# A change to a kernel

A Trainium2 kernel in Tile. Each change is traced through the code before it is run; then its result is given, and at the end why.

## The inputs

From the reference program:

~~~python
D_MODEL = 2048
BATCH = 1
SEQ = 256
DEPTH = 1
CHUNK = 64
PLE_DIM = 256
MIX_WIDTH = D_MODEL
SSM_WIDTH = MIX_WIDTH // 2
SSM_GROUP = 16
SSM_GROUPS = SSM_WIDTH // SSM_GROUP
SSM_STATE = 64
SB_WIDTH = MIX_WIDTH - SSM_WIDTH
SB_HEAD_DIM = 128
SB_HEADS = SB_WIDTH // SB_HEAD_DIM
Q_BLOCK = 128
D_FF = ((8 * D_MODEL // 3 + 255) // 256) * 256
EPS = 1e-6
DT_MIN = 1e-3
DT_MAX = 1e-1
LAMBDA_RE_MAX = -1e-4
kernel_name = "hybrid_s5_stickbreaking_macaron_layer"
_drawn_inputs = setup_inputs
def setup_inputs(seed: int = 0) -> dict:
    key = jax.random.key(seed)
    ks = iter(jax.random.split(key, 40))
    D, F = D_MODEL, D_FF
    G, H, P = SSM_GROUPS, SSM_GROUP, SSM_STATE
    def nrm(shape, scale):
        return scale * jax.random.normal(next(ks), shape, jnp.float32)
    def gain(n):
        return 1.0 + nrm((DEPTH, n), 0.02)
    n_idx = jnp.arange(P, dtype=jnp.float32)
    return {
        "x": nrm((BATCH, SEQ, D), 1.0),
        "p": nrm((DEPTH, BATCH, SEQ, PLE_DIM), 1.0),
        "ffn1_norm": gain(D),
        "ffn1_w_gate": nrm((DEPTH, D, F), D ** -0.5),
        "ffn1_w_up": nrm((DEPTH, D, F), D ** -0.5),
        "ffn1_w_down": nrm((DEPTH, F, D), F ** -0.5),
        "mix_norm": gain(D),
        "w_in": nrm((DEPTH, D, SSM_WIDTH + 3 * SB_WIDTH), D ** -0.5),
        "ssm_lambda_re": -0.5 + nrm((DEPTH, G, P), 0.01),
        "ssm_lambda_im": math.pi * jnp.broadcast_to(n_idx, (DEPTH, G, P)) + nrm((DEPTH, G, P), 0.01),
        "ssm_b_re": nrm((DEPTH, G, P, H), (2 * H) ** -0.5),
        "ssm_b_im": nrm((DEPTH, G, P, H), (2 * H) ** -0.5),
        "ssm_c_re": nrm((DEPTH, G, H, P), (2 * P) ** -0.5),
        "ssm_c_im": nrm((DEPTH, G, H, P), (2 * P) ** -0.5),
        "ssm_log_dt": jax.random.uniform(next(ks), (DEPTH, G), jnp.float32, math.log(DT_MIN), math.log(DT_MAX)),
        "ssm_d": nrm((DEPTH, SSM_WIDTH), 1.0),
        "ssm_w_glu": nrm((DEPTH, SSM_WIDTH, SSM_WIDTH), SSM_WIDTH ** -0.5),
        "ssm_b_glu": nrm((DEPTH, SSM_WIDTH), 0.01),
        "q_norm": gain(SB_HEAD_DIM),
        "k_norm": gain(SB_HEAD_DIM),
        "out_norm_ssm": gain(SSM_WIDTH),
        "out_norm_sb": gain(SB_WIDTH),
        "w_out": nrm((DEPTH, MIX_WIDTH, D), MIX_WIDTH ** -0.5),
        "ffn2_norm": gain(D),
        "ffn2_w_gate": nrm((DEPTH, D, F), D ** -0.5),
        "ffn2_w_up": nrm((DEPTH, D, F), D ** -0.5),
        "ffn2_w_down": nrm((DEPTH, F, D), F ** -0.5),
        "ple_norm": gain(D),
        "w_ple_gate": nrm((DEPTH, D, D), D ** -0.5),
        "w_ple_proj": nrm((DEPTH, PLE_DIM, D), PLE_DIM ** -0.5),
        "ple_post_norm": gain(D),
    }
def setup_inputs(seed=0):
    import zlib
    import numpy as np
    out = dict(_drawn_inputs(seed))
    spreads = {}
    factors = {'ffn1_norm': 7.188,
     'mix_norm': 4.053,
     'ssm_lambda_re': 200.0,
     'ssm_b_re': 3.282,
     'ssm_b_im': 3.354,
     'ssm_c_re': 3.289,
     'ssm_c_im': 3.296,
     'ssm_b_glu': 64.0,
     'q_norm': 8.0,
     'k_norm': 8.0,
     'out_norm_ssm': 58.72,
     'out_norm_sb': 51.536,
     'ffn2_norm': 24.95,
     'ple_norm': 64.0,
     'ple_post_norm': 200.0}
    for name, (base, spread) in spreads.items():
        noise = np.random.default_rng([zlib.crc32(name.encode()), seed]).standard_normal(out[name].shape)
        drawn = base * np.exp(spread * noise) if base else spread * noise
        out[name] = jnp.asarray(drawn.astype(out[name].dtype))
    for name, factor in factors.items():
        out[name] = (out[name] * factor).astype(out[name].dtype)
    return out
~~~

## The kernel

This version passes the check below. Parts that the changes do not touch are left out, as marked.

~~~python
import math
from contextlib import ExitStack, contextmanager
import concourse.bass as bass
import concourse.tile as tile
from concourse import mybir
from concourse._compat import with_exitstack
from concourse.masks import make_identity
F32 = mybir.dt.float32
F32R = mybir.dt.float32r
I32 = mybir.dt.int32
AF = mybir.ActivationFunctionType
ALU = mybir.AluOpType
AX = mybir.AxisListType
# ... lines 14 to 23 left out
NB = 512
# ... lines 25 to 28 left out
def layer_kernel(ctx: ExitStack, tc: tile.TileContext, a: dict, shapes: dict, out: bass.AP):
    nc = tc.nc
    _, T, D = shapes["x"]
# ... lines 32 to 38 left out
    TT = T // P
    ND = D // NB
    KD = D // P
    NF = F // NB
    NR = NG // 2
    NC = T // SL
    assert TT == 2 and NP == 64 and HC == 16 and DH == P and NC == 64 and SW == NH * DH
    cpool = ctx.enter_context(tc.tile_pool(name="const", bufs=1))
    smp = ctx.enter_context(tc.tile_pool(name="small", bufs=9))
    wp = ctx.enter_context(tc.tile_pool(name="wts", bufs=4))
    actp = ctx.enter_context(tc.tile_pool(name="act", bufs=1))
    comp = ctx.enter_context(tc.tile_pool(name="com", bufs=1))
# ... lines 51 to 57 left out
    def get(pool, tag, width=1024, bufs=1):
        return pool.tile([P, width], F32, tag=tag, name=uid(tag), bufs=bufs)
    def com(tag):
        return get(comp, tag, *{"sg": (1024, 1), "h": (1024, 2), "sq": (NB, 1), "mid": (2048, 1)}[tag])
# ... lines 62 to 67 left out
    def small(n=8):
        return smp.tile([P, 8], F32, tag="sm", name=uid("sm"))[:, :n]
# ... lines 70 to 78 left out
    def step():
        for g in list(beside):
            if next(g, beside) is beside:
# ... lines 82 to 85 left out
    def put_off(steps, fn, *args):
        def g():
            for _ in range(steps):
                yield
            fn(*args)
        return start(g())
    def pin(ins):
        return tc.keep_in_program_order(ins)
# ... lines 94 to 98 left out
    def make_masks():
        u = com("h")[:, :P]
# ... lines 101 to 106 left out
    def place_x():
        for t in range(TT):
            x = wp.tile([P, ND, NB], F32, tag="raw", name=uid("x"), bufs=5)
            xt[t][:] = [x[:, n, :] for n in range(ND)]
    def fetch_x(rows):
        place_x()
        for n in range(ND):
# ... lines 114 to 116 left out
    scr_x = dramp.tile([T, D], F32, name="scr_x")
# ... lines 118 to 120 left out
    def load_turned(n):
        turned = com("h" if n != 2 else "sg")
# ... lines 123 to 126 left out
    widths = [KD] * 4 + [NH] * 4 + [1] * 2
# ... lines 128 to 133 left out
    def split(hi, lo, src, scale=None, pinned=False):
        if scale is None:
# ... lines 136 to 142 left out
    def split_each(hi, lo, src, scales):
        for j, scale in enumerate(scales):
            nc.scalar.activation(hi[:, j], src[:, j], AF.Copy, scale=scale)
        for j, scale in enumerate(scales):
# ... lines 147 to 150 left out
    def rsqrt_mean(ss, n, width):
        ms = small(width)
        nc.vector.tensor_scalar(ms, ss, 1.0 / n, EPS, op0=ALU.mult, op1=ALU.add)
        r = small(width)
        nc.scalar.activation(r, ms, AF.Sqrt)
        nc.vector.reciprocal(r, r)
        t = small(width)
        nc.vector.tensor_tensor(out=t, in0=r, in1=r, op=ALU.mult)
        nc.vector.tensor_tensor(out=t, in0=t, in1=ms, op=ALU.mult)
        nc.vector.tensor_scalar(t, t, -0.5, 1.5, op0=ALU.mult, op1=ALU.add)
        nc.vector.tensor_tensor(out=r, in0=r, in1=t, op=ALU.mult)
        return r
# ... lines 163 to 184 left out
        ps = aux()
        for _ in range(n):
            pin(nc.tensor.matmul(ps[:, :P], lhsT=ones, rhs=ones, start=True, stop=True))
    def first_quarters(w, xn):
        rest = com("h")
        raws = [wp.tile([P, 4, NB], F32, tag="raw", name=uid("raw"), bufs=5) for _ in range(2)]
# ... lines 191 to 198 left out
        part = halves("n")
        parts = [[wp.tile([P, 2, NB], F32R, tag=s, name=uid(s)) for s in ("whi", "wlo")] for _ in range(2)]
        for j in range(4):
            xj = rest[:, (j - 1) * T : j * T] if j else gains[:, NCOL:]
            xhi, xlo = (u[:, j, :] for u in part)
# ... lines 204 to 214 left out
        xn.parts[0] = part
# ... lines 216 to 218 left out
    def weight_pair():
# ... lines 220 to 222 left out
        return [
            pool.tile([P, 2, NB], F32R, tag=s, name=uid(s), bufs=3 if pool is extra else None) for s in tags
# ... lines 225 to 230 left out
    def weight_split(raw, nk, own=None):
        for h in range(nk // 2):
            if own:
                hi, lo = (own.tile([P, 2, NB], F32R, name=uid(s)) for s in ("whi", "wlo"))
# ... lines 235 to 238 left out
    def weight_halves(w, k0, nk, n0, own=None):
        raw = wp.tile([P, 4, NB], F32, tag="raw", name=uid("raw"), bufs=5)
        src = w[k0 * P : (k0 + nk) * P, n0 : n0 + NB].rearrange("(j p) n -> p j n", p=P)
        nc.sync.dma_start(raw[:, :nk, :], src)
        return weight_split(raw, nk, own)
    def gemm_half(ps, half, ts, start, stop, cols=slice(0, NB)):
        (ahi, alo), (h, hi, lo) = half
        for j in range(2):
            for t in ts:
                lh = ahi[:, 2 * h + j, t * P : (t + 1) * P]
                ll = alo[:, 2 * h + j, t * P : (t + 1) * P]
                nc.tensor.matmul(ps[t], lhsT=lh, rhs=hi[:, j, cols], start=start and j == 0, stop=False)
                nc.tensor.matmul(ps[t], lhsT=ll, rhs=hi[:, j, cols], start=False, stop=False)
        for j in range(2):
            for t in ts:
                lh = ahi[:, 2 * h + j, t * P : (t + 1) * P]
                nc.tensor.matmul(ps[t], lhsT=lh, rhs=lo[:, j, cols], start=False, stop=stop and j == 1)
    def gemm_block(act, w, n0, nkt, first=()):
        ps = [acc(), acc()]
        for k0 in range(0, nkt, 4):
            part = act(k0 // 4)
            quarter = first[k0 // 4] if k0 // 4 < len(first) else weight_halves(w, k0, min(4, nkt - k0), n0)
            for half in list(quarter):
                k = k0 + 2 * half[0]
                gemm_half(ps, (part, half), range(TT), k == 0, k + 2 == nkt)
                if first and half[0] == 0 and k0 + 4 < nkt:
                    act(k0 // 4 + 1)
                step()
        return ps
    def gemm_pair(act, ws, nkt):
        ps = [[acc(), acc()] for _ in ws]
        last = nkt // 4 - 1
        for ks in (range(last - 1), (last - 1,), (last,)):
            for (w, n0), banks in zip(ws, ps):
                for k in ks:
                    part = act(k)
                    for half in list(weight_halves(w, 4 * k, 4, n0)):
                        gemm_half(banks, (part, half), range(TT), k + half[0] == 0, k == last and half[0] == 1)
                        step()
                if last in ks:
                    yield banks
    def gemm_resident(act, w, n0, nkt, own, own_k, parts=1):
        halves = []
        for k0 in range(0, nkt, 4):
            part = act(k0 // 4)
            for half in weight_halves(w, k0, min(4, nkt - k0), n0, own=own if k0 < own_k else None):
                halves.append((part, half))
        for t in range(TT):
            n = parts if t == TT - 1 else 1
            for c in range(n):
                ps = acc()[:, : NB // n]
                for i, half in enumerate(halves):
                    gemm_half({t: ps}, half, (t,), i == 0, i == len(halves) - 1, slice(c * NB // n, (c + 1) * NB // n))
                yield ps
    class Normed:
        def __init__(self, gain, laid=None, kinds="nnnn", late=1):
            self.early = ND - late
# ... lines 296 to 300 left out
            self.ss = [small(ND) for _ in range(TT)]
            self.r = None
        def block(self, n):
            if self.laid:
                ps = self.laid(n)
            elif n < self.early:
                if n % 2 == 0 or self.mid is None:
                    self.mid = com("mid")
# ... lines 309 to 311 left out
                out = com("h")
                for t in range(TT):
                    turn_blocks(mid, xt[t][n], t, 0, 4)
                soon = n >= ND - 2
# ... lines 316 to 334 left out
        def squares(self, n):
            for t in range(TT):
                pin(nc.scalar.activation(com("sq"), xt[t][n], AF.Square, accum_out=self.ss[t][:, n : n + 1]))
            if n == ND - 1:
                s = small(TT)
                for t in range(TT):
                    nc.vector.tensor_reduce(out=s[:, t : t + 1], in_=self.ss[t], axis=AX.X, op=ALU.add)
                self.r = rsqrt_mean(s, D, TT)
# ... lines 343 to 348 left out
    def whole_rows(pool, parts, pinned=False):
        hi, lo = parts
        u = pool.tile([P, 2, NB], F32, tag="sum", name=uid("whole"), bufs=2)
        added = nc.vector.tensor_tensor(
            out=u.rearrange("p j n -> p (j n)"), in0=hi.bitcast(F32).rearrange("p j t -> p (j t)"),
            in1=lo.bitcast(F32).rearrange("p j t -> p (j t)"), op=ALU.add,
        )
        if pinned:
            pin(added)
        return u.rearrange("p j n -> p (j n)").rearrange("p (j x b) -> p j x b", j=4, b=32)
    def sum_forms(pool, u, kind="n"):
        sums = pool.tile([P, 2, NB], F32, tag="sum", name=uid("rows"), bufs=2)
        s = sums.rearrange("p j n -> p (j n)").rearrange("p (z j x b) -> p z j x b", z=4, j=2, b=32)
        (a11, a21), (a12, a22) = ([u[:, k : k + 2, 4 * t : 4 * t + 4] for t in range(TT)] for k in (0, 2))
        for z, (x, y, op) in enumerate((
            (a21, a22, ALU.subtract), (s[:, 0], a11, ALU.subtract),
            (a11, a21, ALU.subtract), (a12, s[:, 1], ALU.add),
        )):
            nc.vector.tensor_tensor(out=s[:, z], in0=x, in1=y, op=op)
        both = halves(kind)
        split(*both, sums.rearrange("p j n -> p (j n)").rearrange("p (z t) -> p z t", z=4))
        return both
    class Seven:
        def __init__(self, act, sums, ws, pool, turns):
            self.act, self.sums, self.ws, self.pool, self.turns = act, sums, ws, pool, turns
            self.banks = {}
            self.begun = set()
        def bank(self, z):
            if z not in self.banks:
                if z in (1, 2, 4, 5):
                    self.banks[z] = acc()
                else:
                    double = aux()
                    for i, zz in enumerate((6, 7) if z in (6, 7) else (3, 8)):
                        self.banks[zz] = double[:, i * NB : (i + 1) * NB]
                    self.banks[6.7 if z in (6, 7) else 3.8] = double
            return self.banks[z]
        def begin(self, z):
            fresh = z not in self.begun
            self.begun.add(z)
            return fresh
        def product(self, z, left, src, final):
            self.multiply(z, left, self.prepare(src), final)
        def prepare(self, src):
            hi, lo = weight_pair()
            self.last = split(hi, lo, src)
            return hi, lo
        def multiply(self, z, left, parts, final):
            hi, lo = parts
            ps = self.bank(z)
            begin = self.begin(z)
            lh, ll = left
            for j in range(2):
                nc.tensor.matmul(ps, lhsT=lh[j], rhs=hi[:, j], start=begin and j == 0, stop=False)
# ... lines 403 to 406 left out
            t = self.pool.tile([P, 2, NB], F32, tag="sum", name=uid("sum"), bufs=2)
            nc.vector.tensor_tensor(out=t, in0=x, in1=y, op=ALU.add)
            return t
        def load(self, kb):
            raws = []
            for w, n0 in self.ws:
                raw = wp.tile([P, 4, NB], F32, tag="raw", name=uid("raw"), bufs=5)
                nc.sync.dma_start(
                    raw, w[4 * kb * P : 4 * (kb + 1) * P, n0 : n0 + NB].rearrange("(j p) n -> p j n", p=P)
# ... lines 416 to 418 left out
        def lefts(self, kb):
            parts, sums = self.act(kb), self.sums(kb)
# ... lines 421 to 425 left out
        def single(self, kb, one, six, seven):
            b11, b21, b12, b22 = self.load(kb)
            whole, summed = self.lefts(kb)
            final = shared
# ... lines 430 to 437 left out
            nc.scalar.copy(one, self.bank(1))
            self.banks[6] = self.bank(1)
# ... lines 440 to 445 left out
            copied, rest = self.last
            with tc.issue_after(rest):
                added = nc.vector.tensor_tensor(out=six, in0=self.bank(6), in1=one, op=ALU.add)
            with tc.issue_after(copied), tc.issue_after(added.ins):
                parts = self.prepare(b12)
            self.banks[7] = self.bank(1)
            self.multiply(7, summed(2), parts, final)
            put_off(0, nc.vector.tensor_tensor, seven, self.bank(7), six, ALU.add)
            step()
        def chunk(self, kb, final=()):
            if ring[0] is None:
                ring[:] = [self.turns, 0]
            b11, b21, b12, b22 = self.load(kb)
            whole, summed = self.lefts(kb)
            t1 = self.add(b11, b12)
            nc.gpsimd.dma_start(b12, b22, accum_op=ALU.add)
            self.product(1, whole(0, 0), b11, final)
            self.product(5, summed(0), t1, final)
            step()
            t2 = self.add(t1, b22)
            self.product(6, summed(1), t2, final)
            t4 = self.add(t2, b21)
            self.product(4, whole(1, 1), t4, final)
            step()
            self.product(2, whole(1, 0), b21, final)
            self.product(3, summed(3), b22, final)
            copied, rest = self.last
            step()
            with tc.issue_after(copied), tc.issue_after(rest):
                self.product(7, summed(2), b12, final)
            step()
        def column(self, side, kbs, final=False):
            zs = ((2, 4), (3, 8))[side]
            w, n0 = self.ws[side]
            for kb in kbs:
                part = self.act(kb)
                for half in list(weight_halves(w, 4 * kb, 4, n0)):
                    end = final and kb == kbs[-1] and half[0] == 1
                    for t in range(TT):
                        ps = self.bank(zs[t])
                        gemm_half({t: ps}, (part, half), (t,), self.begin(zs[t]), end)
                    step()
    shared = (1, 5, 6, 7)
    def ffn(i, xn, nxt, bg=None):
        wg, wu, wd = (a[f"ffn{i}_w_{s}"][0] for s in ("gate", "up", "down"))
# ... lines 491 to 494 left out
        sevens = pools.enter_context(sums_phase(f"sums{i}"))
# ... lines 496 to 498 left out
        turns = sevens
        sums = []
        mids = {}
        def turned(hp, f, hh):
            pair, n_pair = f // 2, min(2, NF - f // 2 * 2) * 4
            if f % 2 == 0:
                mids[pair] = com("mid")[:, : 128 * TT * n_pair].rearrange(
                    "p (q t f b) -> p q t f b", q=4, t=TT, b=32
                )
            for t in range(TT):
                turn_blocks(mids[pair], hh[:, t * NB : (t + 1) * NB], t, f % 2 * 4, 4)
            if f % 2 or f == NF - 1:
                hf = get(hp, f"hT{pair}", T * n_pair)
                turn_quarters(hf, mids[pair], 8)
                hT.append(by_tile(hf, n_pair))
        for f in range(NF):
            for kb, (at, steps) in enumerate(((2, 8), (5, 11))):
                if bg and f == at:
                    put_off(steps, lambda kb: sums.append(sum_forms(sevens, whole_rows(sevens, xn(kb), pinned=True), "h")), kb)
# ... lines 518 to 523 left out
            if f >= early or f in alone:
                sg, hh = com("sg"), com("h")
                gate_cols, up_cols = ([u[:, t * NB : (t + 1) * NB] for t in range(TT)] for u in (sg, hh))
                def opened(s, g=gate_cols, u=up_cols):
                    nc.scalar.copy(g[0], s.bank(1))
                    nc.vector.tensor_tensor(out=u[0], in0=s.bank(6), in1=g[0], op=ALU.add)
                    nc.vector.tensor_tensor(out=u[1], in0=s.bank(7), in1=u[0], op=ALU.add)
                def gated(s, g=gate_cols, u=up_cols, hh=hh):
                    for z, (ps, other) in enumerate(((s.bank(2), g[0]), (s.bank(4), u[1]))):
                        nc.vector.tensor_tensor(out=g[z], in0=ps, in1=other, op=ALU.add)
                        nc.scalar.activation(g[z], g[z], AF.Silu, scale=xn.rs(z))
                    v = hh.rearrange("p (t n) -> p t n", t=TT)
                    nc.vector.tensor_tensor(
                        out=v, in0=s.bank(5).unsqueeze(1).to_broadcast([P, TT, NB]), in1=v, op=ALU.subtract
                    )
                s = Seven(xn, lambda kb: sums[kb], ((wg, f * NB), (wu, f * NB)), sevens, turns)
                if f == 0:
                    sums.append(sum_forms(sevens, whole_rows(sevens, xn(0))))
                    s.column(0, (1,))
                    s.column(1, (1,))
                    s.chunk(0, shared)
                    put_off(0, opened, s)
                    s.column(0, (2,))
                    s.column(1, (2,))
                    s.column(0, (3,), True)
                    sums.append(sum_forms(sevens, whole_rows(sevens, xn(1))))
                elif f in alone:
                    s.single(0, gate_cols[0], *up_cols)
                    s.column(0, (1, 2, 3), True)
                else:
                    s.chunk(0)
                    s.column(0, (2, 3))
                    s.chunk(1, (*shared, 2, 4))
                    put_off(0, opened, s)
                put_off(0, gated, s)
                def ended(s, g=gate_cols, u=up_cols, hh=hh, f=f, hp=hp):
                    nc.vector.tensor_tensor(out=hh, in0=s.banks[3.8], in1=hh, op=ALU.add)
# ... lines 561 to 565 left out
                s.column(1, (1, 2, 3) if f in alone else (2, 3) if f else (3,), True)
# ... lines 567 to 571 left out
            def gate():
# ... lines 573 to 575 left out
            if f == 0:
                warm_up(10)
                first = first_quarters(wg, xn)
            pg = gemm_block(xn, wg, f * NB, KD, first)
            sg = com("sg")
            if f == 0:
                for n in range(ND):
                    put_off(n, load_x, n)
                    put_off(n + 2, xn.squares, n)
                put_off(6, gate)
            else:
                gate()
            pu = gemm_block(xn, wu, f * NB, KD)
            if prep and f == 0:
                start(prep)
            hh = com("h")
# ... lines 592 to 606 left out
        def opened(s, n):
            sg = com("sg")
            one, six = sg[:, :NB], sg[:, NB:]
            nc.scalar.copy(one, s.bank(1))
            nc.vector.tensor_tensor(out=six, in0=s.bank(6), in1=one, op=ALU.add)
            gather(xt[0][n], one, 0.5)
            for t in range(TT):
                gather(xt[t][n + 1], s.bank(5), 0.5)
            gather(xt[0][n + 1], six, -0.5)
            nc.vector.tensor_tensor(out=one, in0=s.bank(7), in1=six, op=ALU.add)
            gather(xt[1][n], one, 0.5)
            gather(xt[1][n + 1], one, -0.5)
# ... lines 619 to 624 left out
        parts, forms = {}, {}
        def kept(kb):
            if kb not in parts:
                if len(parts) == 2:
                    del parts[next(iter(parts))]
                parts[kb] = act(kb)
            return parts[kb]
        def summed(kb):
            if kb not in forms:
                forms[kb] = sum_forms(sevens, rows(kb))
            return forms.pop(kb) if kb == 0 or n else forms[kb]
        for n in range(0, ND, 2):
            def end(side):
                m = n + side
                for t, z in enumerate(((2, 4), (3, 8))[side]):
                    gather(xt[t][m], s.bank(z), 0.5)
                put_off(0 if m == ND - 2 or m == ND - 1 and m < nxt.early else 2, nxt.block, m)
            s = Seven(kept, summed, ((wd, n * NB), (wd, (n + 1) * NB)), sevens, turns)
            plan = plans[n // 2]
            left = sum(kind == "s" for kind, _ in plan)
            for kind, kb in plan:
                final = (kind, kb) == plan[-1]
                if kind == "f":
                    forms[kb] = sum_forms(sevens, rows(kb))
                    continue
                if kind == "s":
                    left -= 1
                    s.chunk(kb, () if left else shared)
                    if not left:
                        put_off(0, opened, s, n)
                    continue
                for side in range(2):
                    s.column(side, (kb,) if kind == "c" else kb[:: 1 - 2 * side], final)
# ... lines 658 to 667 left out
    def s5_prep(pools):
# ... lines 669 to 672 left out
        scratch = get(base, "s5s", 32 * NR)
# ... lines 674 to 677 left out
        par = get(base, "par", 3 * NR)
# ... lines 679 to 759 left out
        cft = get(base, "cft", 2 * P)
        cfv = cft.rearrange("p (e s q i m) -> p s i q m e", e=2, s=SL, q=NQ, i=2)
        for i, v in enumerate((qr, qi)):
# ... lines 763 to 766 left out
        ps = aux()
# ... lines 768 to 784 left out
        rot = get(sub, "rot", 2 * NR * NC).rearrange("p (i r c) -> p i r c", i=2, c=NC)
# ... lines 786 to 788 left out
        while k < NC:
            for r0, r1 in ((0, NR),) if k < NC // 2 else ((0, NR // 2), (NR // 2, NR)):
# ... lines 791 to 793 left out
                for e in (e1r, e1i):
                    tv.append(get(sub, f"t{len(tv)}")[:, : 2 * n * k].rearrange("p (i r c) -> p i r c", i=2, r=n))
# ... lines 796 to 815 left out
        hq = get(base, "hq").rearrange("p (j l c) -> p j l c", j=2, l=8)
        dd = get(base, "dd", 16 * HC)
        nc.sync.dma_start(dd, a["ssm_d_laid"])
        sub = subs.enter_context(phase("laid"))
        vq = get(sub, "vq", 2 * 9 * HC).rearrange("p (i r) -> p i r", i=2)
        nc.gpsimd.memset(vq, 0.0)
        cfs = scr_coef.rearrange("(g s q x) c -> g s q (x c)", g=2, s=SL, q=NQ)
        def load(q):
            bc, bt, coef = get(sub, "bc", 512, 2), get(sub, "bt"), get(sub, "coef")
# ... lines 825 to 831 left out
        def temps(n):
            return [get(sub, f"t{i}")[:, :n] for i in range(2)]
# ... lines 834 to 836 left out
        for q in range(NQ):
# ... lines 838 to 847 left out
            ce = get(sub, "ce", 2 * 8 * (SL + 1) * HC).rearrange("p (i r k h) -> p i k r h", i=2, r=8, k=SL + 1)
# ... lines 849 to 876 left out
            for i, u in enumerate(both):
# ... lines 878 to 882 left out
            m1 = get(sub, "m1")
# ... lines 884 to 912 left out
    def u_block(pool, n, ps, xn):
        us = com("sg")
# ... lines 915 to 917 left out
    def u_turn(pool, n, us):
        ub = get(pool, "ub")
# ... lines 920 to 925 left out
    def u_part(pool, n, ub):
        ua[n] = get(pool, f"ua{n}")
# ... lines 928 to 931 left out
    def s5_main(pool, zpool):
# ... lines 933 to 936 left out
        def load(q, names):
            for n in names:
                ld[q][n] = get(pool, n, 1024, 2 if n == "rot" else 1)
                nc.sync.dma_start(ld[q][n], scr[n][q])
        m3 = get(pool, "m3", NR * 64).rearrange("p (r c) -> p r c", r=NR)
# ... lines 942 to 948 left out
        def decays(q):
            ld[q]["dec"] = get(pool, "dec")
# ... lines 951 to 976 left out
        def forth(q):
            u, ps = st[q]
            ta, tb = (get(pool, "rt", bufs=3) for _ in range(2))
# ... lines 980 to 982 left out
        def scan(q):
# ... lines 984 to 987 left out
            g = get(pool, "rt", bufs=3)
# ... lines 989 to 992 left out
        def back(q):
            u, g = st[q]
            tc_, td, pr = (get(pool, "rt", bufs=3) for _ in range(3))
# ... lines 996 to 1005 left out
        def outputs(q):
# ... lines 1007 to 1017 left out
            for r in range(4):
                even, own, other = (o + (r % 2 * 2 + r // 2) * NC for o in (0, 256, 512))
                inside(2 * r + 1, own, start=True, stop=True)
                through(1, 0, r, 1, other, start=True)
                inside(2 * r, even, start=True)
                through(1, 1, r, 1, other, stop=True)
# ... lines 1024 to 1026 left out
        def fetch(q):
            yo = com("sq")[:, :256]
# ... lines 1029 to 1034 left out
        def gelu(q):
            if q == 0:
                zs.append(com("mid").rearrange("p (r q w) -> p r q w", r=4, q=NQ))
# ... lines 1038 to 1042 left out
        def channels():
            zt.append(get(zpool, "zt", 2048).rearrange("p (s b c) -> p s b c", s=SL, c=NC))
# ... lines 1045 to 1065 left out
    HB = NB // DH
    def qk_block(pool, dst, n, ps, xn, scale):
        qs, sq = com("sg"), com("h")
# ... lines 1069 to 1071 left out
        ss = small(2 * HB)
        nc.vector.tensor_reduce(out=ss, in_=sq.rearrange("p (h d) -> p h d", d=DH), axis=AX.X, op=ALU.add)
        r = rsqrt_mean(ss, DH, 2 * HB)
# ... lines 1075 to 1087 left out
    def qk_scale(pool, dst, n, pt, scale):
        dst[n] = get(pool, f"{'q' if dst is qT else 'k'}{n}")
        copy = nc.scalar.activation(dst[n], pt, AF.Copy, scale=scale)
        if dst is kT and n == 1:
            pin(copy)
    def attn_scores(pool, begins):
# ... lines 1094 to 1100 left out
        def scores(hp):
            n, h0 = hp // 2, (hp % 2) * 2
# ... lines 1103 to 1108 left out
            for j in range(2):
                hs = (h0 + j) * T
# ... lines 1111 to 1119 left out
        def exps(hp):
            ps, sp = st[hp], get(pool, "sp", W, 2)
# ... lines 1122 to 1147 left out
        def weights(hp):
            sbp[hp] = get(pool, f"w{hp}", W)
            nc.scalar.activation(sbp[hp], st[hp][0][:, :W], AF.Exp)
        for hp, b in enumerate(begins):
            for steps, stage in ((0, scores), (2, exps), (4, logs), (5, parts), (7, passes), (9, weights)):
                put_off(b + steps, stage, hp)
    def rms(steps, sq_acc, n):
        res = []
        def sums():
# ... lines 1157 to 1161 left out
            ss = small(TT)
            nc.vector.tensor_copy(ss, ps[:, : 2 * P].rearrange("p (t o) -> p t o", t=2)[:, :, 0])
            res.append(rsqrt_mean(ss, n, TT))
        put_off(steps, sums)
        return res
    def add_square(pool, total, src, first):
        if first:
            nc.scalar.activation(total, src, AF.Square)
        else:
            sq = get(pool, "sqp", T, 6)
            nc.scalar.activation(sq, src, AF.Square)
            nc.gpsimd.tensor_tensor(out=total, in0=total, in1=sq, op=ALU.add)
    def attn_out(pool, n, parts, sq_acc):
        ps = aux()
# ... lines 1176 to 1203 left out
    def glu(pool, zs):
        w = a["ssm_w_glu"][0]
        sq_acc = get(pool, "sqg", T)
        parts = []
        for n in range(SW // NB):
            ps = [acc(), acc()]
            for k0 in range(0, SW // P, 4):
                zhi, zlo = zs[k0 // 4]
                for h, hi, lo in weight_halves(w, k0, 4, n * NB):
                    for part in range(2):
                        for j in range(2):
                            kt = k0 + 2 * h + j
                            for c in range(4):
# ... lines 1217 to 1219 left out
                                if part == 0:
# ... lines 1221 to 1234 left out
            sg, y = com("sg"), com("h")
# ... lines 1236 to 1242 left out
                su = sg.rearrange("p (c s t k) -> p c s t k", c=4, s=SL, t=TT)[:, :, :, t, :]
                zu = zt[0][:, :, 4 * n : 4 * n + 4, t * NC // TT : (t + 1) * NC // TT].rearrange("p s c k -> p c s k")
                yu = y.rearrange("p (c t s k) -> p c s t k", c=4, s=SL, t=TT)[:, :, :, t, :]
                nc.vector.tensor_tensor(out=yu, in0=su, in1=zu, op=ALU.mult)
            split_each(
                hi, lo, y.rearrange("p (c t) -> p c t", t=T), [col("out_norm_ssm", 4 * n + c) for c in range(4)]
            )
            for c in range(4):
                add_square(pool, sq_acc, y[:, c * T : (c + 1) * T], 4 * n + c == 0)
            parts.append((hi, lo))
        return parts, rms(5, sq_acc, SW)
    n1, nm, n2, npl = Normed("ffn1_norm", load_turned), Normed("mix_norm"), Normed("ffn2_norm", kinds="hhnn", late=0), Normed("ple_norm", late=0)
    ffn(1, n1, nm, s5_prep)
    w_in = a["w_in"][0]
    q0, k0, v0 = SW, SW + NH * DH, SW + 2 * NH * DH
    mix, s5p, atp = ExitStack(), ExitStack(), ExitStack()
    mixp = mix.enter_context(phase("mix"))
    pool = s5p.enter_context(phase("s5"))
    s5_main(pool, mixp)
    for n in range(2):
        u_block(pool, n, gemm_block(nm, w_in, n * NB, KD), nm)
    q_scale = small(1)
    nc.vector.tensor_scalar(q_scale, col("q_norm", 0), DH ** -0.5, None, op0=ALU.mult)
    for n in range(2):
        qk_block(mixp, qT, n, gemm_block(nm, w_in, q0 + n * NB, KD), nm, q_scale)
        qk_block(mixp, kT, n, gemm_block(nm, w_in, k0 + n * NB, KD), nm, col("k_norm", 0))
    s5p.close()
    pool = atp.enter_context(phase("attn"))
    zs, ysb = [], []
    sqa = get(pool, "sqa", T)
    put_off(11, glu_in, zs, 0)
    put_off(13, glu_in, zs, 1)
    attn_scores(pool, (6, 7, 16, 19))
    put_off(16, attn_out, pool, 0, ysb, sqa)
    vt = [get(pool, f"v{t}") for t in range(TT)]
    def values(n, ps):
        for t in range(TT):
            pin(nc.scalar.activation(vt[t][:, n * NB : (n + 1) * NB], ps[t], AF.Copy, scale=nm.rs(t)))
    for n in range(2):
        put_off(2, values, n, gemm_block(nm, w_in, v0 + n * NB, KD))
    put_off(12, attn_out, pool, 1, ysb, sqa)
    yss, rss = glu(pool, zs)
    rsb = rms(9, sqa, NH * DH)
    w_out = a["w_out"][0]
    sides = [w_out[side * SW : (side + 1) * SW, :] for side in range(2)]
    both = gemm_pair(lambda k: yss[k], [(sides[0], n * NB) for n in range(2)], SW // P)
    for n, side in ((0, 0), (1, 0), (0, 1), (1, 1), (2, 0), (2, 1), (3, 0), (3, 1)):
        y, r = ((yss, rss), (ysb, rsb))[side]
        ps = next(both) if n < 2 and not side else gemm_block(lambda k: y[k], sides[side], n * NB, SW // P)
        for t in range(TT):
            nc.vector.scalar_tensor_tensor(
                out=xt[t][n], in0=ps[t], scalar=r[0][:, t : t + 1], in1=xt[t][n], op0=ALU.mult, op1=ALU.add
            )
        if side:
            for t in range(TT):
                nc.gpsimd.dma_start(scr_x[t * P : (t + 1) * P, n * NB : (n + 1) * NB], xt[t][n])
            put_off(0 if n == ND - 1 else 2, n2.block, n)
    atp.close()
    mix.close()
    ffn(2, n2, npl)
    fin = ctx.enter_context(phase("ple"))
    pT = [fin.tile([P, PD // P, T], F32R, name=f"pT{i}") for i in range(2)]
    pg = get(fin, "pg", D)
    def fetch_p():
        rows = com("sq")
        nc.sync.dma_start(rows, a["p_turned"])
        split(pT[0], pT[1], rows.rearrange("p (j t) -> p j t", t=T))
    def fetch_gain():
        nc.sync.dma_start(pg, a["ple_post_norm"][0].partition_broadcast(P))
        put_off(5, nc.scalar.activation, pg, pg, AF.Copy, 0.0, -0.5)
    put_off(7, fetch_gain)
    put_off(12, fetch_p)
    ss = [small(ND) for _ in range(TT)]
    es = [get(fin, f"e{n}") for n in range(ND)]
    def ple(n, t, gate, proj):
        sl = slice(t * NB, (t + 1) * NB)
        nc.vector.tensor_tensor(out=gate[:, sl], in0=proj, in1=gate[:, sl], op=ALU.mult)
        nc.scalar.activation(com("sq"), gate[:, sl], AF.Square, accum_out=ss[t][:, n : n + 1])
        nc.vector.tensor_tensor(
            out=es[n][:, sl], in0=gate[:, sl], in1=pg[:, n * NB : (n + 1) * NB], op=ALU.mult
# ... lines 1323 to 1392 stand in the diff
    nc.vector.tensor_reduce(out=early, in_=ss[t][:, : ND - 1], axis=AX.X, op=ALU.add)
    nc.vector.tensor_scalar(early, early, 1.0 / D, EPS, op0=ALU.mult, op1=ALU.add)
    cols = [slice(t * NB + c * W, t * NB + (c + 1) * W) for c in range(2)]
    def es_part(c):
        pin(nc.gpsimd.tensor_tensor(
            out=es[n][:, cols[c]], in0=gate[:, cols[c]], in1=pg[:, n * NB + c * W : n * NB + (c + 1) * W], op=ALU.mult
        ))
    for c, (ahead, total) in enumerate(((early, part), (part, ms))):
        pin(nc.vector.tensor_tensor(out=gate[:, cols[c]], in0=next(projs), in1=gate[:, cols[c]], op=ALU.mult))
        square = small(1)
        pin(nc.vector.scalar_tensor_tensor(
            out=com("sq")[:, :W], in0=gate[:, cols[c]], scalar=1.0, in1=gate[:, cols[c]], op0=ALU.mult, op1=ALU.mult,
            accum_out=square,
        ))
        if c:
            pin(nc.vector.tensor_scalar(total, square, 1.0 / D, ahead, op0=ALU.mult, op1=ALU.add))
        else:
            pin(nc.gpsimd.tensor_scalar(total, square, 1.0 / D, ahead, op0=ALU.mult, op1=ALU.add))
        es_part(c)
    by_pe = 2
    both = aux()
    pin(nc.tensor.matmul(both[:, :NB], lhsT=ident, rhs=xt[t][by_pe], start=True, stop=False, skip_group_check=True))
    for _ in range(10):
        pin(nc.tensor.matmul(
            both[:, NB:], lhsT=ident_r, rhs=pT[0].rearrange("p j t -> p (j t)"), start=True, stop=True,
            skip_group_check=True,
        ))
    both = both[:, :NB]
    pin(nc.scalar.activation(root, ms, AF.Sqrt))
    pin(nc.vector.reciprocal(r, root))
    pin(nc.vector.scalar_tensor_tensor(out=tmp, in0=r, scalar=ms, in1=r, op0=ALU.mult, op1=ALU.mult))
    pin(nc.vector.scalar_tensor_tensor(out=r, in0=tmp, scalar=-3.0, in1=r, op0=ALU.add, op1=ALU.mult))
    diag = own.tile([P, P], F32, name="diag")
    nc.scalar.activation(diag, ident, AF.Copy, scale=r)
    nc.tensor.matmul(
        both, lhsT=diag, rhs=es[by_pe][:, t * NB : (t + 1) * NB], start=False, stop=True, skip_group_check=True
    )
    for n_ in range(ND):
        if n_ != by_pe:
            add(t, n_, r)
    nc.scalar.copy(xt[t][by_pe], both)
    nc.scalar.dma_start(out[0, t * P : (t + 1) * P, by_pe * NB : (by_pe + 1) * NB], xt[t][by_pe])
_INS = ["x", "not_ahead", "ffn1_w_gate", "ffn1_w_up", "ffn1_w_down", "w_in", "ssm_w_glu", "w_out", "ffn2_w_gate", "ffn2_w_up",
        "ffn2_w_down", "w_ple_gate", "w_ple_proj", "ple_post_norm", "turned", "p_turned", "ssm_par",
        "ssm_bc", "ssm_b_turned",
        "ssm_d_laid"]
def steps_order(n):
    import numpy as np
    return np.arange(n).reshape(-1, P // SL, SL).transpose(0, 2, 1).reshape(-1)
def laid_out(inputs):
    import numpy as np
    a = {n: np.asarray(v) for n, v in inputs.items()}
    def turned(v):
        return v.T.reshape(-1, P, v.shape[0]).transpose(1, 0, 2).reshape(P, -1)
    def halves(v):
        v = v.reshape(-1, 2, *v.shape[1:]).copy()
        v[1::2] = v[1::2, ::-1].copy()
        v = v.reshape(-1, 4, 2, *v.shape[1:]).swapaxes(1, 2).reshape(v.shape)
        return np.moveaxis(v, 0, 2).reshape(P, v.shape[0], *v.shape[3:])
    def eights(re, im):
        v = np.stack([halves(re), halves(im)], 2)
        return v.reshape(P, v.shape[1] // 8, -1)
    b = [a[n][0] for n in ("ssm_b_re", "ssm_b_im")]
    c = [a[n][0].transpose(0, 2, 1) for n in ("ssm_c_re", "ssm_c_im")]
    bt = np.stack(b).reshape(2, -1, 8, 2, *b[0].shape[1:]).transpose(3, 5, 1, 0, 2, 4)
    bt = np.repeat(bt.reshape(2, 1, bt.shape[1], -1), SL, 1).reshape(P, -1)
    d = a["ssm_d"][0].reshape(-1, 2, b[0].shape[2]).copy()
    d[1::2] = d[1::2, ::-1].copy()
    dl = np.zeros((4, 2 * d.shape[2], 2, d.shape[0] // 4, d.shape[2]), d.dtype)
    for h in range(d.shape[2]):
        dl[:, h, :, :, h] = d[:, :, h].reshape(-1, 4, 2).transpose(1, 2, 0)
    states = a["ssm_lambda_re"].shape[2]
    order = steps_order(a["x"].shape[1])
    x = a["x"][0][order]
    step = order[:P]
    return {
        "x": x[None],
        "not_ahead": (step[:, None] >= step[None, :]).astype(np.float32),
        "turned": np.concatenate([*(a[n][0].reshape(-1, P).T for n in COLUMNS), turned(x)], 1),
        "p_turned": turned(a["p"][0, 0][order]),
# ... lines 1473 to 1498 left out
~~~

## The check

Each version is built for the chip and then run in the instruction-level simulator with its race detector on. The run must end, and the outputs must be finite and agree with the reference within bounds. A version can fail by a data race, a semaphore race, a deadlock, NaN or inf, wrong values, a read of memory that it has not written, or a refusal by the build. The simulator fills memory that was never written with NaN and refuses most reads of bytes that still belong to an earlier tile. Tile gives a tile its slot at its first write; tiles of one tag take their slots in the order in which the code first writes them, while other ready work may be reordered; a deadlock over slots is found when the kernel is built.

## Change 1, to the kernel above

~~~diff
--- before.py
+++ after.py
@@ -1323,70 +1323,82 @@
         )
     def sigmoid(sg, t, ps):
         return nc.scalar.activation(sg[:, t * NB : (t + 1) * NB], ps, AF.Sigmoid, scale=npl.rs(t))
-    def gate_block(ps):
-        gate = com("h")
-        for t in range(TT):
-            sigmoid(gate, t, ps[t])
-        return gate
     def proj_block(n, gate):
         ps = gemm_block(lambda k: pT, a["w_ple_proj"][0], n * NB, PD // P)
         for t in range(TT):
             ple(n, t, gate, ps[t])
     wg = a["w_ple_gate"][0]
-    g0, g1 = es[2:]
-    h0, h1 = ([g[:, t * NB : (t + 1) * NB] for t in range(TT)] for g in (g0, g1))
-    def opened(s):
+    gates = [es[2], es[3], com("h"), com("h")]
+    def columns(pair):
+        return ([g[:, t * NB : (t + 1) * NB] for t in range(TT)] for g in gates[2 * pair : 2 * pair + 2])
+    def opened(s, pair):
+        h0, h1 = columns(pair)
         nc.scalar.copy(h0[0], s.bank(1))
         nc.vector.tensor_tensor(out=h1[0], in0=s.bank(6), in1=h0[0], op=ALU.add)
         nc.vector.tensor_tensor(out=h1[1], in0=s.bank(7), in1=h1[0], op=ALU.add)
-    def crossed(s):
-        v = g1.rearrange("p (t n) -> p t n", t=TT)
+    def gated(s, pair):
+        h0, h1 = columns(pair)
+        v = gates[2 * pair + 1].rearrange("p (t n) -> p t n", t=TT)
+        nc.vector.tensor_tensor(out=h0[0], in0=s.bank(2), in1=h0[0], op=ALU.add)
+        nc.vector.tensor_tensor(out=h0[1], in0=s.bank(4), in1=h1[1], op=ALU.add)
+        for t in range(TT):
+            sigmoid(gates[2 * pair], t, h0[t])
         nc.vector.tensor_tensor(
             out=v, in0=s.bank(5).unsqueeze(1).to_broadcast([P, TT, NB]), in1=v, op=ALU.subtract
         )
-    def gated(s):
-        for t, (ps, other) in enumerate(((s.bank(2), h0[0]), (s.bank(4), h1[1]))):
-            nc.vector.tensor_tensor(out=h0[t], in0=ps, in1=other, op=ALU.add)
-            sigmoid(g0, t, h0[t])
-        crossed(s)
     with sums_phase("sums3") as sevens:
         forms = {1: sum_forms(sevens, whole_rows(sevens, npl(1)), "h")}
+        def second_form():
+            forms[2] = sum_forms(sevens, whole_rows(sevens, npl(2)), "h")
         s = Seven(npl, forms.get, ((wg, 0), (wg, NB)), sevens, sevens)
         s.column(0, (0,))
         s.column(1, (0,))
         s.chunk(1, shared)
-        put_off(0, opened, s)
+        put_off(0, opened, s, 0)
         s.column(0, (2,))
         s.column(1, (2,))
         s.column(0, (3,), True)
-        put_off(0, gated, s)
+        put_off(0, gated, s, 0)
+        put_off(2, second_form)
         s.column(1, (3,), True)
-        nc.vector.tensor_tensor(out=g1, in0=s.banks[3.8], in1=g1, op=ALU.add)
+        nc.vector.tensor_tensor(out=gates[1], in0=s.banks[3.8], in1=gates[1], op=ALU.add)
         for t in range(TT):
-            sigmoid(g1, t, h1[t])
+            sigmoid(gates[1], t, gates[1][:, t * NB : (t + 1) * NB])
+        s = Seven(npl, forms.get, ((wg, 2 * NB), (wg, 3 * NB)), sevens, sevens)
+        s.chunk(1)
+        s.column(0, (0, 3))
+        s.chunk(2, (*shared, 2, 4))
+        put_off(0, opened, s, 1)
+        put_off(0, gated, s, 1)
     own = ctx.enter_context(phase("own"))
-    proj_block(0, g0)
-    proj_block(1, g1)
-    proj_block(2, gate_block(gemm_block(npl, wg, 2 * NB, KD)))
+    for n in range(ND - 1):
+        proj_block(n, gates[n])
+    gate = gates[n + 1]
     n = ND - 1
-    gate = com("h")
-    gates = gemm_resident(npl, a["w_ple_gate"][0], n * NB, KD, own, KD - 8)
+    last = [(npl(kb), half) for kb in (0, 3) for half in weight_halves(wg, 4 * kb, 4, n * NB, own=own)]
     projs = gemm_resident(lambda k: pT, a["w_ple_proj"][0], n * NB, PD // P, own, PD // P, 2)
+    def last_gate(t):
+        z = (3, 8)[t]
+        for part, half in last:
+            gemm_half({t: s.bank(z)}, (part, half), (t,), s.begin(z), half is last[-1][1])
+        g = gate[:, t * NB : (t + 1) * NB]
+        pin(nc.vector.tensor_tensor(out=g, in0=s.bank(z), in1=g, op=ALU.add))
+        pin(sigmoid(gate, t, g))
     def add(t, n_, r):
         x, g = xt[t][n_], es[n_][:, t * NB : (t + 1) * NB]
         nc.vector.scalar_tensor_tensor(out=x, in0=g, scalar=r, in1=x, op0=ALU.mult, op1=ALU.add)
         nc.sync.dma_start(out[0, t * P : (t + 1) * P, n_ * NB : (n_ + 1) * NB], x)
     t = 0
-    sigmoid(gate, t, next(gates))
+    last_gate(t)
     ple(n, t, gate, next(projs))
-    s = small(1)
-    nc.vector.tensor_reduce(out=s, in_=ss[t], axis=AX.X, op=ALU.add)
-    r = rsqrt_mean(s, D, 1)
+    total = small(1)
+    nc.vector.tensor_reduce(out=total, in_=ss[t], axis=AX.X, op=ALU.add)
+    r = rsqrt_mean(total, D, 1)
     nc.vector.tensor_scalar(r, r, -2.0, None, op0=ALU.mult)
     for n_ in range(ND):
         add(t, n_, r)
     t = 1
-    pin(sigmoid(gate, t, next(gates)))
+    last_gate(t)
     pin(nc.scalar.activation(small(1), ones[:, :1], AF.Sqrt))
     W = NB // 2
     early, part, ms, root, r, tmp = (small(1) for _ in range(6))
~~~

### Trace

1. The diff, hunk by hunk.
   - `gate_block` is removed, with its `com("h")` tile and its two sigmoids.
   - `gates = [es[2], es[3], com("h"), com("h")]` replaces `g0, g1`. `columns(pair)` gives [128, 512] views.
   - `opened`, `gated` take `pair`; `crossed` is folded into `gated`. They touch banks 1, 2, 4, 5, 6, 7.
   - `second_form` adds `forms[2]`: two tiles of tag "sum" in pool `sevens` and one `halves("h")` pair.
   - `put_off(2, second_form)` stands between `s.column(0, (3,), True)` and `s.column(1, (3,), True)`.
   - A second `Seven` for columns 2 and 3: `chunk(1)`, `column(0, (0, 3))`, `chunk(2, ...)`, then two put-off calls.
   - `proj_block` runs in a loop for n = 0, 1, 2, and `gate = gates[n + 1]`.
   - `last` and `last_gate` replace `gemm_resident` for the gate, with banks 3 and 8 of the second `Seven`.
   - `s` for the sum of squares becomes `total`.

2. Algebra of the second `Seven`. Row blocks 1 and 2 go through the chunks, and blocks 0 and 3 through `column(0, (0, 3))` for side 0 and through `last` for side 1. Each of the four blocks is counted once per side. `chunk(2, (*shared, 2, 4))` ends 1, 5, 6, 7, 2 and 4; banks 3 and 8 end in `last_gate` at `half is last[-1][1]`. Nothing is missing.

3. Order inside `gated`. `h0[1]` is made from bank 4 and `h1[1]` before `v` is overwritten by bank 5 minus `v`. The old code called `crossed` after both adds, so the order of those reads is kept. `last_gate` then adds bank 3 or 8 to `g` and takes the sigmoid, as the first pair does with `s.banks[3.8]`. Each of these vector instructions has one PSUM operand, which the Trainium skill's PSUM page allows (two would read the second as zeros).

4. Do the names hold? After the loop n = 2, so `gate = gates[3]`, which `gated(s, 1)` has filled. `last_gate` reads the global `s`; renaming to `total` keeps `s` a `Seven` for t = 1, where the old `s = small(1)` would have broken `s.bank(z)`. The later loop rebinds `total` only after its last use.

5. Do the two "h" tiles fit? `com("h")` has 2 buffers. They are first written in `opened(s, 1)`, and no printed line after that takes another `com("h")`. Earlier holders end with the blocks of `npl`. No clash is visible.

6. When does `second_form` run? `put_off` builds a generator that yields `steps` times and then calls `fn`. `step()` advances each generator once. The body of `start` is left out. But `single` does `put_off(0, nc.vector.tensor_tensor, seven, ...)` and then `step()`, a pattern that makes sense only if the first advance comes from `step()`. With that, a count of 2 means the third `step()` after registration.

7. Steps after registration. `s.column(1, (3,), True)` has one kb; `weight_halves(w, 12, 4, n0)` goes to `weight_split`, which runs `for h in range(nk // 2)`, two halves, and `column` calls `step()` per half. Steps one and two are spent as yields (`gated`, registered before, runs at step one). Then come the add to `gates[1]`, two sigmoids and the new `Seven`, with no step. Next is `s.chunk(1)`.

8. Inside `chunk(1)`, in order: `t1 = self.add(b11, b12)`, the accumulate DMA, `self.product(1, ...)`, `self.product(5, summed(0), t1, final)`, then `step()`. That is the third step, so `second_form` runs here, before `t2 = self.add(t1, b22)`. `forms[2]` thus exists in time for `chunk(2)`, which closes the question of a missing entry in `forms.get`.

9. Which slots does it take there? `add` makes `self.pool.tile([P, 2, NB], F32, tag="sum", ..., bufs=2)`, with `self.pool` being `sevens` (fourth argument of `Seven(npl, forms.get, ..., sevens, sevens)`). `whole_rows(sevens, ...)` makes `u` with tag "sum", bufs=2, in the same pool. `sum_forms(sevens, ...)` makes `sums`, same tag and pool. So first writes of this tag run: t1, u, sums (rows), t2, t4.

10. By hand with two slots, A and B.
    - t1 is written into A. Its readers are the split for product 5 and the add that makes t2.
    - u is written into B once older holders are gone. Its readers are the four vector instructions that write `s[:, z]`, that is, the rows tile.
    - rows needs a slot at its first write, `s[:, 0]`. B cannot be free: the same instruction reads `a21` and `a22`, views of u. A is free only when t1's last reader, `t2 = self.add(t1, b22)`, has run.
    - t2's add needs a slot for its own output. It comes after rows in the order of this tag. Even out of that order, A is held by t1, which that add reads, and B by u, which rows must read.

    rows waits for t1, t1 for the t2 add, and the t2 add for a slot that only rows, or itself, could free. The cycle closes.

11. Could something open it? t2 written before u would free t1, but the code writes u before t2, and tiles of one tag are first written in code order. Could the earlier passing uses show the same mix? In `ffn`, `sums.append(sum_forms(...))` at f == 0 stands outside `chunk`, before it or after a column; the put-off form at f == 2 takes its steps where the code's gate and up products for early f go through `gemm_block`, which uses no "sum" tile, and the one at f == 5 is put off by 11 steps, likely past `single` into a column; in the down pass `kind == "f"` makes the form between chunks. None falls between t1 and t2, where two live "sum" tiles meet a third.

12. Were `start` to advance the generator at once, `second_form` would run at the second step of `column(1, (3,), True)`, with no t1 alive, and the cycle would vanish. The left-out body cannot be read, but step 6 makes this unlikely.

13. Remaining places. PSUM: the first `Seven` takes the double tile for 3 and 8 first, then 6 and 7; the second takes 6 and 7 first, then 3 and 8, after their readers (`opened`, the add to `gates[1]`) are traced. `both = aux()` follows after bank 6.7 is read. The counts of `acc` and `aux` are left out. `own` holds four halves for `last`, as the old `KD - 8` did, so space does not grow there. `proj_block(0)` has its single `step()` after its matmuls, and there `opened` and `gated` run before `ple(0)`; waiting for bank 1's reader is one-way.

14. Weighing. The arithmetic, names and operands hold. The one fault is the slot cycle on tag "sum" in `sevens`, at the first step of the second `chunk(1)`. It does not depend on timing, since the trace order fixes it, and would be met when the build allocates slots, before any value is computed. Forecast: the build reports a deadlock.

Verdict before the run: it deadlocks (chance of passing: 8 in 100).

### Result

The version deadlocked.

~~~text
DeadlockException: Deadlock detected!
Tile raw_2819_15110 (needed by I-15111, InstDMACopy from kernel.py::242) is waiting for a slot of tag 'raw' of pool 'wts' (bufs=5); all of that tag's slots are held by raw_2785_14978, raw_2786_14980, raw_2814_15076, x_2342_12725, x_2343_12726.
Tile rows_2795_15009 (needed by I-15010, InstTensorTensor from kernel.py::367) is waiting for a slot of tag 'sum' of pool 'sums3' (bufs=2); all of that tag's slots are held by sum_2787_14982, whole_2794_15007.
If the tiles on a line above must be live at the same time, raise bufs= for their tag or give some of them another tag.
  line 1505, in kernel: with tile.TileContext(nc) as tc:
~~~

## Trying a fix

Step 10 found it: rows_2795 is the rows tile, whole_2794 is u and sum_2787 is t1, both slots of 'sum' in 'sums3' held. raw_2785 and raw_2786 are likely the stuck chunk's loads. The form must come before t1; a count of 1 puts it inside the preceding column.

~~~diff
--- before.py
+++ after.py
@@ -1360,5 +1360,5 @@
         s.column(0, (3,), True)
         put_off(0, gated, s, 0)
-        put_off(2, second_form)
+        put_off(1, second_form)
         s.column(1, (3,), True)
         nc.vector.tensor_tensor(out=gates[1], in0=s.banks[3.8], in1=gates[1], op=ALU.add)
~~~

The column takes two steps, so the form is made at its second one, after every reader of the first chunk's sums is written; u and rows then fill two slots and t1 follows them. The form stays in "h" halves beside forms[1], whose count is left out, but ffn likely keeps two such forms. A hidden fault in the late banks 3 and 8, or a count of acc, remains possible, though both read as one-way waits. Chance of passing: 85 in 100.

The patched version passed the check.

The run confirms that a count of 1 clears the slot cycle and that no second fault stops this check; it was not run on a chip. The patch cures the fault and keeps the whole change. It only moves the place where the form is written in the code: from inside the second `chunk(1)`, between t1 and t2, to before the add to `gates[1]`. The try's sentence that the form must come before t1 is too strict. By the slots of 'sum' alone, the form could also be made at a `step()` after the readers of t4 are written and before `chunk(2)`; that was not run. The forecast's count of "h" halves was a guess at left-out lines, and the run contradicts none of it.

## Why change 1 failed

The rule: tiles of one tag share `bufs` slots, as the message shows, and they are first written in code order, as the check states. A tile whose first write reads another tile of its tag needs a second slot while that one is held.

Before the change, the form of this phase was made outside `chunk`, ahead of the first column. Inside `chunk`, the sums t1, t2 and t4 need two slots at a time, and nothing else took the tag between them.

On a chip. The build stops while the instructions are being ordered, so no program exists and nothing reaches a chip.

The trace in hindsight. The forecast was right, by the true cause. Steps 7 to 10 decided it.

The word "global" in step 4 is wrong: `s` is a local of the kernel function, which `last_gate` reads when it is called, and the conclusion there stands.

Step 6 inferred that `start` does not advance the generator, since its body is left out. Tile numbers 2787 for t1 and 2794 for whole settle that: the form was made after t1. Step 12's doubt closes with it.

Step 11's account of the earlier puts in `ffn` rested on left-out lines, among them the value of `early`. Step 13's counts of `acc` and `aux` were also unseen; the patched version passed with its PSUM use unchanged.

The trace named no second fault, and the run of the patched version showed none.

To carry over. When a helper that takes slots of a tag is deferred by a number of steps, count the `step()` calls to where it lands, and check how many tiles of that tag are live there against its `bufs`.
